# A change to a kernel

A Trainium2 kernel in raw Bass. Each change is traced through the code before it is run; then its result is given, and at the end why.

## The inputs

From the reference program:

~~~python
D_MODEL = 1024
BATCH = 1
SEQ = 512
DEPTH = 1
CHUNK = 64
Q_BLOCK = 128
N_MEM = 256
EPS = 1e-6
SB_HD = 128
SB_HEADS = D_MODEL // SB_HD
SB_W = SB_HEADS * SB_HD
ML_HEADS = 4
ML_HD = D_MODEL // ML_HEADS
ML_W = ML_HEADS * ML_HD
X_HEADS = 4
X_HD = D_MODEL // X_HEADS
X_W = X_HEADS * X_HD
CONV_W = 4
D_FF = 4 * D_MODEL
N_BRANCH = 3
IN_SIZES = (SB_W, SB_W, SB_W, ML_W, ML_W, ML_W, ML_W, ML_HEADS, ML_HEADS, X_W, N_BRANCH * D_MODEL)
IN_SPLITS = tuple(int(v) for v in np.cumsum(IN_SIZES)[:-1])
N_IN = int(sum(IN_SIZES))
GRID_W = 64
CTX_LEN = 256
N_BRANCH_2 = 4
MIX_WIDTH = D_MODEL // N_BRANCH_2
POOL_WINDOWS = (2, 4, 8, 16)
POOL_GROUPS = len(POOL_WINDOWS)
FNET_GROUPS = 4
HYENA_ORDER = 2
HYENA_BANDS = 16
HYENA_POS_DIM = 1 + 2 * HYENA_BANDS
HYENA_FILTER_HIDDEN = 64
HYENA_DECAY_TARGET = 1e-2
HYENA_FAST_DECAY = 0.3
HYENA_SLOW_DECAY = 1.5
HYENA_DECAY_SHIFT = 0.05
SHORT_CONV = 3
NA_HEAD_DIM = 64
NA_HEADS = MIX_WIDTH // NA_HEAD_DIM
NA_WIN_H = 8
def setup_inputs(seed=0):
    out = dict(first_inputs(seed))
    for name, value in second_inputs(seed + 1).items():
        if name != "x":
            out[name + "_2"] = value
    return out
def setup_inputs(seed=0):
    import zlib
    import numpy as np
    out = dict(_drawn_inputs(seed))
    spreads = {}
    factors = {'g_mix': 4.226,
     'b_gate': 8.0,
     'conv_b': 64.0,
     'ml_norm_g': 8.0,
     'g_mem': 8.0,
     'q_norm_g': 8.0,
     'k_norm_g': 8.0,
     'g_mlp': 3.335,
     'ctx_2': 6.533,
     'c_ctx_2': 3.08,
     'b_mod_2': 8.0,
     'norm1_g_2': 8.0,
     'norm2_g_2': 40.668,
     'pool_scale_2': 59.437,
     'hyena_conv_b_2': 29.659,
     'hyena_filt_w1_2': 6.187,
     'hyena_filt_b1_2': 8.0,
     'hyena_filt_w2_2': 5.972,
     'hyena_filt_b2_2': 8.0,
     'hyena_filt_w3_2': 5.218,
     'hyena_filt_b3_2': 39.774,
     'hyena_freq_2': 8.0,
     'na_rpb_2': 200.0,
     'ffn_conv_b_2': 200.0,
     'final_norm_g_2': 25.722}
    for name, (base, spread) in spreads.items():
        noise = np.random.default_rng([zlib.crc32(name.encode()), seed]).standard_normal(out[name].shape)
        drawn = base * np.exp(spread * noise) if base else spread * noise
        out[name] = jnp.asarray(drawn.astype(out[name].dtype))
    for name, factor in factors.items():
        out[name] = (out[name] * factor).astype(out[name].dtype)
    return out
~~~

## The kernel

This version passes the check below. Parts that the changes do not touch are left out, as marked.

~~~python
from contextlib import ExitStack
import numpy as np
import concourse.bass as bass
from concourse import mybir
F32 = mybir.dt.float32
F32R = mybir.dt.float32r
ALU = mybir.AluOpType
ACT = mybir.ActivationFunctionType
AX = mybir.AxisListType.X
P = 128
D = 1024
KT = D // P
S = 512
TT = S // P
# ... lines 15 to 19 left out
X_HEADS, X_HD = 4, 256
FF_TILES = 4 * D // P
# ... lines 22 to 77 left out
    def do(self, emit, *waits, counter=None):
        counter = counter or self.counter
        loop = self.prog.loop
        event = self.prog.count(counter)
        for w in waits:
            if isinstance(w, Last) and w.pending and w.event is not None:
                loop.heads.setdefault(self, []).append(w.event)
            elif loop and isinstance(w, Event) and w.loop is not loop:
                loop.heads.setdefault(self, []).append(w)
        if loop:
            waits = [w for w in waits if isinstance(w, Last) or w.loop is loop]
        def step(e, j):
            newest = {}
            for w in waits:
                back = 0
                if isinstance(w, Last):
                    if w.pending:
                        if w.name not in w.pending.marks:
                            continue
                        back, w = 1, w.pending.marks[w.name]
                    elif w.event is None:
                        continue
                    else:
                        w = w.event
                value, at = w.value(j, loop, back), w.reached(loop, back)
                if w.counter not in newest or at > newest[w.counter][0]:
                    newest[w.counter] = at, value
            for c, (_, value) in newest.items():
                if not isinstance(value, int) or value > 0:
                    e.wait_ge(c.sem, value)
            emit(e, j).then_inc(counter.sem, counter.step)
        (loop.bodies.setdefault(self, []) if loop else self.steps).append(step)
        return event
# ... lines 111 to 124 left out
    def mark(self, name, event):
        (self.loop.marks if self.loop else self.marks)[name] = event
        return event
    def last(self, name):
        if self.loop is None:
            return Last(self.marks.get(name))
        if name in self.loop.marks:
            return Last(self.loop.marks[name])
        return Last(self.marks.get(name), pending=self.loop, name=name)
# ... lines 134 to 161 left out
class Machine:
# ... lines 163 to 175 left out
    def place(self, name, kib, shape, dtype=F32):
        return self.nc.alloc_sbuf_tensor_at(name, shape, dtype, offset=self.base + int(kib * 1024))
# ... lines 178 to 234 left out
    def bank_free(self, b):
        return self.prog.last(f"bank{b} free")
    def free_bank(self, b, event):
        self.prog.mark(f"bank{b} free", event)
    def product_tile(self, b, hi, lo, *waits, cols=S, later=None):
# ... lines 240 to 247 left out
        return self.take(mm, self.bank_free(b), *waits, later=later)
    def before_group(self):
        self.split_high(self.prog.chunk + LEAD)
    def product_group(self, hi, lo, ready, cols=S):
        c, slots = self.prog.chunk, [(self.prog.chunk + i) % SLOTS for i in range(4)]
        self.prog.chunk += 4
        waits = [Event(self.lo_split, c + i + 1) for i in range(4)] + [self.bank_free(b) for b in slots]
# ... lines 255 to 270 left out
    def product_rows(self, banks, hi, lo, k0, nk, width, total_k, *waits, later=None):
# ... lines 272 to 281 left out
        if k0 == 0:
            waits = (*waits, *(self.bank_free(b) for b in banks))
# ... lines 284 to 287 left out
def program(nc, t):
# ... lines 289 to 291 left out
    prog, last, mark, place, bank = m.prog, m.prog.last, m.prog.mark, m.place, m.bank
# ... lines 293 to 314 left out
    class Norm:
# ... lines 316 to 323 left out
        def add(self):
            k, a = self.squared.pop(0)
            q = self.sq[k % len(self.sq)]
            self.sum = pe.do(lambda e, j: e.matmul(bank[self.bank][:, 0:self.n], ones, q[:], start=(k == 0), stop=(k == KT - 1)),
                             a, got_consts, m.bank_free(self.bank))
            mark(f"{self.name} sq{k % len(self.sq)} read", self.sum)
        def root(self):
            n, r = self.n, self.r
            a = act.do(lambda e, j: e.activation(r[:], bank[self.bank][:, 0:n], ACT.Sqrt, bias=epsc, scale=1.0 / D), self.sum, eps_set)
# ... lines 333 to 350 left out
        def tiles(self, hi, lo, gain, shift, *waits, after={}, ks=range(KT)):
            events, low = [], None
            for k in ks:
                following = self.tile(k, hi, lo, gain, shift, *waits)
                if low:
                    events.append(low())
                low = following
                for step in after.get(k, ()):
                    step()
            return events + [low()]
    cin = cols[:, COL_AT["c"]:COL_AT["c"] + 16].rearrange("p (w k) -> p k w", w=2)
    cact, csg = (small[:, i:i + 16].rearrange("p (k w) -> p k w", w=2) for i in (184, 200))
    a = act.do(lambda e, j: e.activation(csg, cin, ACT.Sigmoid), got_cols)
    x = dve.do(lambda e, j: e.tensor_tensor(cact, csg, cin, ALU.mult), a)
    a = act.do(lambda e, j: e.activation(crhs[:, :, 0:2], cact, ACT.Copy), x)
    c_ready = dve.do(lambda e, j: e.tensor_tensor(crhs[:, :, 2:4], cact, crhs[:, :, 0:2].bitcast(F32), ALU.subtract), a)
    def mod_pair(b, row, at, *waits, later=None):
        for c in range(2):
            def mm(e, j, whi, wlo, c=c):
                for n in range(4):
                    k, w = 4 * c + n, slice(n * 256, (n + 1) * 256)
                    e.matmul(bank[b][0:4, 0:256], crhs[:, k, :], whi[:, w], start=(k == 0), stop=False, skip_group_check=True)
                    i = e.matmul(bank[b][0:2, 0:256], crhs[:, k, 0:2], wlo[:, w], start=False, stop=(k == KT - 1), skip_group_check=True)
                return i
            used = m.take(mm, c_ready, *([m.bank_free(b)] if c == 0 else []), later=later)
        made = []
        def copy():
            made.append(dve.do(lambda e, j: e.tensor_copy(row[0:4, :], bank[b][0:4, 0:256]), used, last("mod row read"), *waits))
        def turn():
            def both(e, j):
                for i in range(2):
                    ins = e.matmul(bank[b][:, 256 + 4 * i:260 + 4 * i], row[:, i * P:(i + 1) * P], ident[:, 0:4], start=True, stop=True)
                return ins
            made.append(mark("mod row read", pe.do(both, made[0], got_consts)))
        def add():
            m.free_bank(b, dve.do(lambda e, j: e.tensor_reduce(mod[:, bass.ds(at(j), 2), :], bank[b][:, 256:264].rearrange("p (t s w) -> p t w s", t=2, s=2),
                                                               AX, ALU.add), made[1]))
        return copy, turn, add
    def run_all(steps):
        for step in steps:
            step()
        steps.clear()
    def raw_tile(b, dst, *waits, on_act=None):
        w = m.product_tile(b, hhi, hlo, h_ready, later=on_act)
        store = lambda: m.free_bank(b, act.do(lambda e, j: e.activation(dst(j), bank[b][:], ACT.Copy), w, *waits))
        if on_act is None:
            store()
        else:
            on_act.append(store)
    def dve_now():
        return Event(dve.counter, dve.counter.n)
    def act_now():
        return Event(act.counter, act.counter.n)
    def pe_now():
        return Event(pe.counter, pe.counter.n)
    def used_now():
        return Event(m.used, m.used.n)
    norm = Norm("norm_mix", x0, S, 136)
    m.before_group()
    for k in range(KT):
        norm.square(k, got_x[k // 2])
        norm.add()
    norm.root()
    h_tiles = norm.tiles(hhi, hlo, lambda k: col("g_mix", k), None)
    h_ready = h_tiles[-1]
    q = place("sb_q", 104, [P, KT, S])
    k_ = place("sb_k", 120, [P, KT, S])
    v = place("sb_v", 136, [P, TT, D])
    yhi, ylo = place("sb_yhi", 104, [P, KT, S], F32R), place("sb_ylo", 120, [P, KT, S], F32R)
    spl = place("sb_sp", 152, [P, 1280])
    att = place("sb_att", 157, [P, 1280])
    tmp = place("sb_tmp", 162, [P, 1280])
    tm2 = place("sb_tm2", 167, [P, 1280])
    def tiles_to(dst, scale, hi, lo, base=0, cols_=S, count=SLOTS):
        for u in range(count):
            b = prog.chunk % 4
            w = m.product_tile(b, hi, lo, h_ready, cols=cols_)
            ev = act.do(lambda e, j, u=u, b=b: e.activation(dst[:, j * SLOTS + (u + base), 0:cols_], bank[b][:, 0:cols_], ACT.Copy, scale=scale), w)
            m.free_bank(b, ev)
    def rows_to(hi, lo, width, toks, store):
        nk = CHUNK // width
        for k0 in range(0, KT, nk):
            w = m.product_rows(list(range(toks)), hi, lo, k0, nk, width, KT, h_ready)
        for tt in range(toks):
            m.free_bank(tt, store(tt, bank[tt][:, 0:width], w))
    for u, (b, w) in enumerate(m.product_group(hhi, hlo, h_tiles)):
        m.free_bank(b, act.do(lambda e, j, u=u, b=b: e.activation(q[:, u, :], bank[b][:], ACT.Copy, scale=SB_HD ** -0.5), w, h_ready))
    tiles_to(q, SB_HD ** -0.5, hhi, hlo, base=4)
    prog.loop_of(2, SLOTS, lambda: tiles_to(k_, 1.0, hhi, hlo))
    prog.loop_of(2, SLOTS, lambda: rows_to(hhi, hlo, 512, TT, lambda tt, ps, w: act.do(
        lambda e, j: e.activation(v[:, tt, bass.ds(j * 512, 512)], ps, ACT.Copy), w)))
    sb_in = act_now()
    CUT = [0, 512, 896, 1152, 1280]
    mo = place("ml_o", 190.5, [P, KT, S])
    kst = place("sb_kst", 172, [P, S])
    vst = place("sb_vst", 174, [P, TT, P])
    def span(c):
        return slice(CUT[c], CUT[c + 1])
# ... lines 449 to 459 stand in the diff
        for c in range(TT):
            a = act.do(lambda e, j, c=c: e.activation(tmp[:, span(c)], bank[4 + c][:, 0:S - P * c], ACT.Abs), z, last("sb tmp read"))
        a = act.do(lambda e, j: e.activation(tmp[:], tmp[:], ACT.Exp, scale=-1.0), a)
        a = act.do(lambda e, j: e.activation(tmp[:], tmp[:], ACT.Ln, bias=1.0), a)
        run_all(on_act)
        for c in range(TT):
            s1 = dve.do(lambda e, j, c=c: e.scalar_tensor_tensor(spl[:, span(c)], bank[4 + c][:, 0:S - P * c], 0.0, tmp[:, span(c)],
                                                                 ALU.max, ALU.add), a, last("sb spl read"))
        mark("sb tmp read", s1)
        for c in range(TT):
            s2 = dve.do(lambda e, j, c=c: e.tensor_tensor(spl[:, diag(c)], spl[:, diag(c)], C["keep_before"], ALU.mult), s1, got_consts)
        for c in range(TT):
            def sums(e, j, c=c):
                out = bank[4 + c]
                e.matmul(out[:, 0:P], ident, C["hide_not_before"], start=False, stop=False, skip_group_check=True)
                for jj in range(c, TT):
                    i = e.matmul(out[:, (jj - c) * P:S - P * c], C["neg_lower"] if jj == c else C["neg_ones"], spl[:, span(jj)],
                                 start=False, stop=(jj == TT - 1), skip_group_check=True)
                return i
            r = pe.do(sums, s2)
# ... lines 480 to 486 stand in the diff
            y = pe.do(lambda e, j, c=c: e.matmul(bank[3][:, c * P:S], vst[:, c, :], att[:, span(c)], start=(c == 0), stop=(c == TT - 1),
                                                 skip_group_check=True), x, vs, m.bank_free(3))
        turn()
        mark("sb vst read", y)
        run_all(on_act)
        mark("sb att read", y)
# ... lines 493 to 498 stand in the diff
        def body():
            for u in range(SLOTS):
                b, half = prog.chunk % 4, u % 2
                g = act.do(lambda e, j, u=u, half=half: e.activation(sig[half][:], raw[:, j * SLOTS + u, :], ACT.Sigmoid, bias=bias(j * SLOTS + u)),
                           raw_in, y_ready, last(f"sig{half} read"))
                w = m.product_tile(b, bhi, blo, y_ready)
                if first:
                    x = dve.do(lambda e, j, b=b, u=u, half=half: e.tensor_tensor(resid[:, j * SLOTS + u, :], bank[b][:], sig[half][:], ALU.mult), w, g)
                    m.free_bank(b, x)
                else:
                    x = dve.do(lambda e, j, b=b, half=half: e.tensor_tensor(prod[:], bank[b][:], sig[half][:], ALU.mult), w, g, last("prod read"))
                    m.free_bank(b, x)
                    mark("prod read", dve.do(lambda e, j, u=u: e.tensor_tensor(resid[:, j * SLOTS + u, :], resid[:, j * SLOTS + u, :], prod[:], ALU.add), x))
                mark(f"sig{half} read", x)
        prog.loop_of(2, SLOTS, body)
    def colj(name, i):
        return cols[:, bass.ds(i + COL_AT[name], 1)]
    stored_gates(True, resid, yhi, ylo, lambda i: colj("b_gate", i))
    sb_done = used_now()
    mqk = place("ml_qk", 104, [P, 2 * KT, S])
    mq, mk = mqk[:, 0:KT, :], mqk[:, KT:2 * KT, :]
    hm = place("ml_hm", 120, [P, ML_HEADS, TT, ML_HD])
    mv = place("ml_v", 136, [P, TT, ML_HEADS, ML_HD + 1])
    wgt = place("ml_w", 152.25, [P, 1280])
    pmat = place("ml_p", 157.25, [P, 1280])
    kst2 = place("ml_kst", 162.25, [P, 2, S])
    r_i, r_f, r_t, r_a = (place(n, at, [P, S]) for n, at in (("ml_i", 174.5), ("ml_f", 166.25), ("ml_t", 176.5), ("ml_a", 178.5)))
    pad = [place(f"ml_pad{i}", 152.25 + 2.25 * i, [P, S + 3]) for i in range(2)]
    acc = [place(f"ml_acc{i}", 156.75 + 2 * i, [P, S]) for i in range(2)]
    csig = [place(f"ml_csig{i}", 160.75 + 2 * i, [P, S]) for i in range(2)]
    selst = place("ml_sel", 168.25, [P, P])
    dg = place("ml_dg", 168.75, [P, TT, P])
    sqst = [place(f"ml_sq{i}", 170.75 + i, [P, ML_HD]) for i in range(2)]
    mgate = place("ml_gate", 174.5, [P, KT, S])
    hst = place("ml_hst", 152.25, [P, TT, ML_HD])
    rows = [place(f"ml_row{i}", 156.25 + 2 * i, [P, S]) for i in range(2)]
    ml_sig = [place(f"ml_sig{i}", 162.25 + 2 * i, [P, S]) for i in range(2)], place("ml_prod", 166.25, [P, S])
    mhi, mlo = place("ml_yhi", 104, [P, KT, S], F32R), place("ml_ylo", 136, [P, KT, S], F32R)
    for i in range(2):
        zero = dve.do(lambda e, j, i=i: e.memset(pad[i][:, 0:3], 0.0), sb_done)
    onescol = dve.do(lambda e, j: e.memset(mv[:, :, :, ML_HD:ML_HD + 1], 1.0), sb_done)
    bi = prog.chunk % 4
    wi = m.product_tile(bi, hhi, hlo, h_ready)
    bf = prog.chunk % 4
    wf = m.product_tile(bf, hhi, hlo, h_ready)
    f1 = act.do(lambda e, j: e.activation(r_f[:], bank[bf][:], ACT.Identity, bias=col("b_f")), wf, sb_done)
    i1 = act.do(lambda e, j: e.activation(r_i[:], bank[bi][:], ACT.Identity, bias=col("b_i")), wi, sb_done)
    m.free_bank(bi, i1)
    m.free_bank(bf, f1)
    a = act.do(lambda e, j: e.activation(r_t[:], r_f[:], ACT.Abs), f1, i1)
    a = act.do(lambda e, j: e.activation(r_t[:], r_t[:], ACT.Exp, scale=-1.0), a)
    a = act.do(lambda e, j: e.activation(r_t[:], r_t[:], ACT.Ln, bias=1.0), a)
    x = dve.do(lambda e, j: e.scalar_tensor_tensor(r_f[:], r_f[:], 0.0, r_t[:], ALU.min, ALU.subtract), a)
    x1 = dve.do(lambda e, j: e.memset(r_a[:], 1.0), sb_done)
    x = dve.do(lambda e, j: e.tensor_tensor_scan(r_t[:], r_a[:], r_f[:], 0.0, ALU.mult, ALU.add), x, x1)
    x = dve.do(lambda e, j: e.tensor_tensor(r_i[:], r_i[:], r_t[:], ALU.subtract), x)
    x = dve.do(lambda e, j: e.tensor_tensor_scan(r_f[:], r_a[:], r_i[:], 0.0, ALU.mult, ALU.max), x)
# ... lines 556 to 589 left out
    for tt in range(TT):
        ta = pe.do(lambda e, j, tt=tt: e.transpose(bank[4][:, tt * P:(tt + 1) * P], r_i[:, tt * P:(tt + 1) * P], ident), gate_rows, m.bank_free(4))
        tg = pe.do(lambda e, j, tt=tt: e.transpose(bank[5][:, tt * P:(tt + 1) * P], r_t[:, tt * P:(tt + 1) * P], ident), gate_rows, m.bank_free(5))
# ... lines 593 to 600 left out
    def ml_head():
        sl = dve.do(lambda e, j: e.tensor_copy(selst[:], consts[:, j + CONSTS.index("sel0"), :]), last("selst read"))
        ks = dve.do(lambda e, j: e.tensor_copy(kst2[:], mk[:, bass.ds(j * 2, 2), :]), conv_done, last("ml kst read"))
        mx = pe.do(lambda e, j: e.matmul(bank[3][:], selst[:], r_f[:], start=True, stop=True), sl, ml_in, m.bank_free(3))
        mark("selst read", mx)
        for c in range(TT):
# ... lines 607 to 611 left out
            sc = pe.do(scores, ks, m.bank_free(4 + c))
        mark("ml kst read", sc)
        on_act = []
        for k in range(2):
            raw_tile(k, lambda j, k=k: mgate[:, j * 2 + k, :], rows_in, on_act=on_act)
# ... lines 617 to 630 left out
        run_all(on_act)
        for i in range(TT):
# ... lines 633 to 641 left out
            a = act.do(lambda e, j, i=i: e.activation(hm[:, j, i, :], bank[4 + i][:, 0:ML_HD], ACT.Copy, scale=rden[:, i:i + 1]), d, ks)
# ... lines 643 to 645 left out
        copy, turn, add = mod_pair(2, mod_row, lambda j: j * 2 + 16, later=on_act)
        run_all(on_act)
        copy()
# ... lines 649 to 658 left out
    def ml_out():
        pairs = [mod_pair(i, mod_row, lambda j, i=i: j * 4 + (24 + 2 * i)) for i in range(2)]
        for hh in range(2):
# ... lines 662 to 665 left out
            for c in range(2):
# ... lines 667 to 671 left out
                tr = pe.do(turn, x, m.bank_free(b))
# ... lines 673 to 686 left out
    xv = place("x_v", 136, [P, MT, D])
# ... lines 688 to 692 left out
    xvst = place("x_vst", 184, [P, MT, X_HD])
# ... lines 694 to 701 left out
    for h in range(X_HEADS):
        for k in range(2):
            b = 2 * (h % 2) + k
            raw_tile(b, lambda j, i=2 * h + k: xq[:, i, :], ml_done)
            squared = act.do(lambda e, j, k=k, b=b, h=h: e.activation(xsq[h % 2][:, k, :], bank[b][:], ACT.Square), last(f"xsq{h % 2} read"))
            m.free_bank(b, squared)
        copy, turn, add = mod_pair(4, mod_row_x, lambda j, h=h: 32 + 2 * h, ml_done, row_zero)
# ... lines 709 to 713 left out
            norm.root()
        copy()
        def columns(e, j, h=h):
            for tt in range(TT):
                for k in range(2):
                    i = e.matmul(bank[5][:, tt:tt + 1], xsq[h % 2][:, k, tt * P:(tt + 1) * P], ones[:, 0:1], start=(k == 0), stop=(k == 1))
            return i
        c = mark(f"xsq{h % 2} read", pe.do(columns, squared, m.bank_free(5)))
        m.free_bank(5, act.do(lambda e, j, h=h: e.activation(small[:, 68 + 4 * h:72 + 4 * h], bank[5][:, 0:TT], ACT.Sqrt, bias=epsc, scale=1.0 / X_HD), c))
        turn()
        add()
    m.before_group()
    mem_tiles = norm.tiles(memhi, memlo, lambda k: col("g_mem", k), None, ml_done)
    mem_ready = mem_tiles[-1]
    gqk = small[:, 64:66]
    x = dve.do(lambda e, j: e.tensor_tensor(gqk, cols[:, COL_AT["q_norm_g"]:COL_AT["q_norm_g"] + 2],
                                            cols[:, COL_AT["k_norm_g"]:COL_AT["k_norm_g"] + 2], ALU.mult))
    gqk_set = dve.do(lambda e, j: e.tensor_scalar(gqk, gqk, X_HD ** -0.5, None, ALU.mult), x)
    group = m.product_group(memhi, memlo, mem_tiles, cols=M)
    for i in range(KT):
        b, w = group[i] if i < 4 else (prog.chunk % 4, m.product_tile(prog.chunk % 4, memhi, memlo, mem_ready, cols=M))
        stored = act.do(lambda e, j, i=i, b=b: e.activation(xk[:, i, :], bank[b][:, 0:M], ACT.Copy), w, ml_done)
        m.free_bank(b, stored)
    def key_norm(h):
        a = act.do(lambda e, j: e.activation(xsqk[:], xk[:, 2 * h:2 * h + 2, :], ACT.Square), stored, last("xsqk read"))
        def over_head(e, j):
            for k in range(2):
                i = e.matmul(bank[4][:, 0:M], ones, xsqk[:, k, :], start=(k == 0), stop=(k == 1))
            return i
        s_ = mark("xsqk read", pe.do(over_head, a, m.bank_free(4)))
        a = act.do(lambda e, j: e.activation(xr[:, 0:M], bank[4][:, 0:M], ACT.Sqrt, bias=epsc, scale=1.0 / X_HD), s_, last("xr read"))
        m.free_bank(4, a)
        x = dve.do(lambda e, j: e.reciprocal(xr[:, 0:M], xr[:, 0:M]), a)
        for k in range(2):
            x = dve.do(lambda e, j, k=k: e.scalar_tensor_tensor(xk[:, 2 * h + k, :], xk[:, 2 * h + k, :], gqk[:, k:k + 1], xr[:, 0:M],
                                                                ALU.mult, ALU.mult), x, gqk_set)
        mark("xr read", x)
    for half in range(2):
        for k0 in range(0, KT, 2):
            w = m.product_rows([2 * half, 2 * half + 1], memhi, memlo, k0, 2, 512, KT, mem_ready)
            if k0 % 4 == 0:
                key_norm(2 * half + k0 // 4)
        for tt in range(MT):
            b = 2 * half + tt
            m.free_bank(b, act.do(lambda e, j, tt=tt, b=b, half=half: e.activation(xv[:, tt, half * 512:(half + 1) * 512], bank[b][:], ACT.Copy), w, ml_done))
    mem_done = used_now()
    xgate = place("x_gate", 104, [P, KT, S])
    rq_set = dve.do(lambda e, j: e.reciprocal(small[:, 68:84], small[:, 68:84]), act_now())
    mxs, nb, rsum, rinv = small[:, 84:88], small[:, 88:92], small[:, 92:96], small[:, 96:100]
    def x_head():
        qs = dve.do(lambda e, j: e.tensor_copy(xqst[:], xq[:, bass.ds(j * 2, 2), :]), rq_set, last("xqst read"))
        vs = dve.do(lambda e, j: e.tensor_copy(xvst[:], xv[:, :, bass.ds(j * X_HD, X_HD)]), last("xvst read"))
        for tt in range(TT):
            def logits(e, j, tt=tt):
                for k in range(2):
                    i = e.matmul(bank[4 + tt][:, 0:M], xqst[:, k, tt * P:(tt + 1) * P], xk[:, j * 2 + k, :], start=(k == 0), stop=(k == 1))
                return i
            lg = pe.do(logits, qs, m.bank_free(4 + tt))
# ... lines 772 to 779 stand in the diff
            a = act.do(lambda e, j, tt=tt: e.activation(xp[:, tt, :], bank[4 + tt][:, 0:M], ACT.Exp, bias=nb[:, tt:tt + 1],
                                                        scale=small[:, bass.ds(j * 4 + (68 + tt), 1)], accum_out=rsum[:, tt:tt + 1]), x, last("xp read"))
            m.free_bank(4 + tt, a)
        mark("nb read", a)
        run_all(on_act)
        x = dve.do(lambda e, j: e.reciprocal(rinv, rsum), a)
        for tt in range(TT):
            x2 = dve.do(lambda e, j, tt=tt: e.tensor_scalar(xp[:, tt, :], xp[:, tt, :], rinv[:, tt:tt + 1], None, ALU.mult), x)
        for mt in range(MT):
            def turn(e, j, mt=mt):
                for tt in range(TT):
                    i = e.transpose(bank[4 + mt][:, tt * P:(tt + 1) * P], xp[:, tt, mt * P:(mt + 1) * P], ident)
                return i
            tr = pe.do(turn, x2, m.bank_free(4 + mt))
            a = act.do(lambda e, j, mt=mt: e.activation(xpt[:, mt, :], bank[4 + mt][:], ACT.Copy), tr, last("xpt read"))
# ... lines 795 to 800 stand in the diff
                    i = e.matmul(bank[6 + c][:], xvst[:, mt, c * P:(c + 1) * P], xpt[:, mt, :], start=(mt == 0), stop=(mt == MT - 1))
# ... lines 802 to 811 stand in the diff
    stored_gates(False, xgate, xhi, xlo, lambda i: colj("b_gate", i + 16))
    x_done = used_now()
    mixhi, mixlo = place("mixhi", 104, [P, KT, S], F32R), place("mixlo", 120, [P, KT, S], F32R)
    m.before_group()
    gated = dve_now()
    mix_tiles = [m.split(lambda j, k=k: mixhi[:, k, :], lambda j, k=k: mixlo[:, k, :], lambda j, k=k: resid[:, k, :], gated, x_done) for k in range(KT)]
    mix_ready = mix_tiles[-1]
    got_x = m.fetch("in_x_again", resid[:], t["xT"], mix_ready)
    gsc = small[:, 100:148]
    x = dve_now()
    for w in range(2):
        x = dve.do(lambda e, j, w=w: e.tensor_tensor(mod[:, :, w], mod[:, :, w], cols[:, COL_AT["b_mod"]:COL_AT["b_mod"] + 48], ALU.add), x)
    SH1, SC1, G1, SH2, SC2, G2 = range(0, 48, 8)
    for at, which, gain, scale in ((0, 0, "norm1_g", SC1), (8, 1, "norm1_g", SC1), (16, 0, "norm2_g", SC2)):
        mod_ready = dve.do(lambda e, j, at=at, which=which, gain=gain, scale=scale: e.scalar_tensor_tensor(
            gsc[:, at:at + 8], mod[:, scale:scale + 8, which], 1.0, cols[:, COL_AT[gain]:COL_AT[gain] + 8], ALU.add, ALU.mult), x)
    ctx = place("ctx", 136, [P, KT, M])
    chi, clo = place("ctxhi", 144, [P, KT, M], F32R), place("ctxlo", 152, [P, KT, M], F32R)
    kctx = place("kctx", 198.25, [P, 2, M])
    vctx = place("vctx", 200.25, [P, MT, MIX])
    got_ctx = m.fetch("in_ctx", ctx[:], t["ctxT"], x_done, dve_now(), act_now())
    ctx_norm, norm = Norm("norm_ctx", ctx, M, 160, sums=6), Norm("norm_mlp", resid, S, 164)
    group = m.product_group(mixhi, mixlo, mix_tiles)
    for i in range(KT):
        if i < 4:
            b, w = group[i]
        else:
            b = prog.chunk % 4
            w = m.product_tile(b, mixhi, mixlo, mix_ready)
        if i in (1, 2):
            for k in range(4 * (i - 1), 4 * i):
                ctx_norm.square(k, got_ctx)
                ctx_norm.add()
        x = dve.do(lambda e, j, i=i, b=b: e.tensor_tensor(resid[:, i, :], bank[b][:], resid[:, i, :], ALU.add), w, got_x)
        m.free_bank(b, x)
        if i:
            norm.add()
        norm.square(i, x)
        if i == 2:
            ctx_norm.root()
        elif 3 <= i < 7:
            ctx_tiles = ctx_norm.tiles(chi, clo, lambda k: gsc[:, 8 + k:9 + k], lambda k: mod[:, SH1 + k, 1:2], mod_ready,
                                       ks=(2 * (i - 3), 2 * (i - 3) + 1))
    norm.add()
    out_done = used_now()
    norm.root()
    splits, stores, ctx_banks = [], [], (2, 3)
    for b in range(2):
        w = m.product_tile(b, chi, clo, ctx_tiles[-1], cols=M, later=splits)
        stores.append(lambda b=b, w=w: m.free_bank(b, act.do(lambda e, j: e.activation(kctx[:, b, :], bank[b][:, 0:M], ACT.Copy), w)))
    for k0 in (0, 4):
        w = m.product_rows(ctx_banks, chi, clo, k0, 4, MIX, KT, ctx_tiles[-1], later=splits)
    for tt, b in enumerate(ctx_banks):
        stores.append(lambda tt=tt, b=b, w=w: m.free_bank(b, act.do(lambda e, j: e.activation(vctx[:, tt, :], bank[b][:, 0:MIX], ACT.Copy), w)))
    splits[0]()
    h_tiles = norm.tiles(hhi, hlo, lambda k: col("g_mlp", k), None, out_done,
                         after={0: [splits[1]], 1: [stores[0]], 2: [splits[2]], 3: [stores[1], splits[3]], 4: [m.before_group], 5: stores[2:]})
    h_ready = h_tiles[-1]
# ... lines 870 to 885 left out
    def down(hi, lo, nk, ready, finish, beside=()):
        for n in range(nk // 2):
# ... lines 888 to 895 left out
            w = m.take(mm, ready, *([m.bank_free(o) for o in range(4)] if n == 0 else []))
# ... lines 897 to 950 left out
    def filters(made):
        p1 = pe.do(lambda e, j: e.matmul(bank[4][0:64, :], fw1[:], feats[:], start=True, stop=True), got_f[0], got_f[1], m.bank_free(4))
        s1 = sine(fh1[:], bank[4][0:64, :], cols[0:64, COL_AT["filt_b1"]:COL_AT["filt_b1"] + 1], p1)
        yield
        p2 = pe.do(lambda e, j: e.matmul(bank[5][0:64, :], fw2[:], fh1[:], start=True, stop=True), s1, got_f[2], m.bank_free(5))
# ... lines 956 to 959 left out
        def absolute_sum(tt, ready):
            for half in range(2):
                b = 6 + half
                n = pe.do(lambda e, j, half=half, b=b: e.matmul(bank[b][:], ones, fabs[:, half * 512:(half + 1) * 512],
                                                                start=(tt == 0), stop=(tt == TT - 1)), ready, *([m.bank_free(b)] if tt == 0 else []))
            mark("fabs read", n)
            return n
        for tt in range(TT):
            for half in range(2):
                b = 4 + half
                p3 = pe.do(lambda e, j, tt=tt, half=half, b=b: e.matmul(bank[b][:], fh2[:, tt * P:(tt + 1) * P], fw3[:, half * 512:(half + 1) * 512],
                                                                        start=True, stop=True), s2, one_row, got_f[3], m.bank_free(b))
# ... lines 972 to 1000 left out
        made.extend((split_done, norm_done))
    def spectrum(dst, hi, lo):
        for n in range(2):
# ... lines 1004 to 1011 left out
            w = m.take(mm, sd, *[m.bank_free(2 * n + f) for f in range(2)])
# ... lines 1013 to 1016 left out
    h_tiles = norm.tiles(hhi, hlo, lambda k: gsc[:, k:k + 1], lambda k: mod[:, SH1 + k, 0:1], ff_done)
# ... lines 1018 to 1027 left out
    def pooling(i, stored):
# ... lines 1029 to 1052 left out
        y = pe.do(lambda e, j: e.matmul(bank[4 + i][:], pw[:, i, :], counts[:], start=True, stop=True), x, got_pw, m.bank_free(4 + i))
# ... lines 1054 to 1068 left out
    made = []
    filter_steps = filters(made)
# ... lines 1071 to 1097 left out
        m.free_bank(tt, act.do(lambda e, j, tt=tt: e.activation(nv[:, tt, :], bank[tt][:, 0:MIX], ACT.Copy), w))
    pj_done = act_now()
    sd, kn_set = made
# ... lines 1101 to 1112 left out
    for tt in range(TT):
        for i in range(2):
            y = pe.do(lambda e, j, tt=tt, i=i: e.matmul(bank[4 + tt][:, i * 256:(i + 1) * 256], pj[:, FNET + i, tt * P:(tt + 1) * P], cs64[:],
                                                        start=(i == 0), stop=(i == 1), skip_group_check=True), pj_done, got_cs, m.bank_free(4 + tt))
# ... lines 1117 to 1121 left out
    def position_chunk(s, n, parts, ready, later=None):
# ... lines 1123 to 1131 left out
        return m.take(mm, ready, *([m.bank_free(0), m.bank_free(1)] if s == n == 0 else []), later=later)
# ... lines 1133 to 1155 left out
    def hyena_order():
        turned = []
        for i, b in enumerate((2, 0)):
# ... lines 1159 to 1162 left out
            turned.append(pe.do(turn, mix_in, last("hyena z made"), m.bank_free(b)))
# ... lines 1164 to 1170 left out
        for dst in (zc, zs):
            on_act, used = [], []
            for n in range(2):
                def mm(e, j, whi, wlo, n=n):
                    for f in range(2):
                        for k in range(TT):
                            w = slice((f * TT + k) * P, (f * TT + k + 1) * P)
                            out = bank[n][:, f * MIX:(f + 1) * MIX]
                            e.matmul(out, whi[:, w], zh[:, k, :], start=(k == 0), stop=False, skip_group_check=True)
                            e.matmul(out, whi[:, w], zl[:, k, :], start=False, stop=False, skip_group_check=True)
                            ins = e.matmul(out, wlo[:, w], zh[:, k, :], start=False, stop=(k == TT - 1), skip_group_check=True)
                    return ins
                used.append(m.take(mm, z_ready, m.bank_free(n), later=on_act))
# ... lines 1184 to 1187 left out
            run_all(on_act)
# ... lines 1189 to 1205 left out
        on_act = []
        for n in range(2):
            position_chunk(0, n, part(ych, ycl), ready, on_act)
        yield
        run_all(on_act)
        ready = product(zc, ks_, zs, kr, ALU.add, ysh, ysl, ys)
        yield
        for n in range(2):
            w_out = position_chunk(1, n, part(ysh, ysl), ready, on_act)
            yield
            run_all(on_act)
# ... lines 1217 to 1224 left out
        mark("hyena z made", x)
# ... lines 1226 to 1229 left out
    def mixers():
# ... lines 1231 to 1233 left out
        def scores(hh, tq, qs):
            q = qz[hh][tq % 2]
            s1 = pe.do(lambda e, j: e.matmul(bank[4][:], q[:], pj[:, j + NK, :], start=True, stop=True), qs, m.bank_free(4))
            s2 = pe.do(lambda e, j: e.matmul(bank[5][:, 0:M], q[:], kctx[:, j, :], start=True, stop=True), qs, m.bank_free(5))
# ... lines 1238 to 1255 left out
        def outputs(hh, tq, probs):
            ph, at = slice(64 * hh, 64 * hh + 64), slice(tq * P, (tq + 1) * P)
            for b, k0, nk in ((6, 0, TT), (7, TT, MT)):
# ... lines 1259 to 1262 left out
                tr = pe.do(turn, probs, m.bank_free(b))
# ... lines 1264 to 1268 left out
        def weighted(hh, tq, staged):
            ph, at = slice(64 * hh, 64 * hh + 64), slice(tq * P, (tq + 1) * P)
            def out(e, j):
                for k in range(TT + MT):
                    ins = e.matmul(bank[3][ph, at], nvst[:, k, :], prt[:, k, :], start=(k == 0), stop=(k == TT + MT - 1), skip_group_check=True)
                return ins
            y = pe.do(out, staged, m.bank_free(3))
# ... lines 1276 to 1303 left out
    gs = [place(f"gate{b}", 138 + 2 * b, [P, S]) for b in range(GATES2)]
    mg, mp = place("mg", 146, [P, S]), place("mgp", 148, [P, S])
    na_done = act_now()
    def merge_tiles():
        for u in range(4):
            for b in range(GATES2):
                w = m.product_tile(b, hhi, hlo, h_ready)
                g = act.do(lambda e, j, b=b: e.activation(gs[b][:], bank[b][:], ACT.Sigmoid), w, y_ready, last(f"gate{b} read"))
# ... lines 1312 to 1320 left out
            w = m.take(mm, y_ready, *[m.bank_free(4 + b) for b in range(GATES2)])
# ... lines 1322 to 1324 left out
            for b in range(1, GATES2):
                x = dve.do(lambda e, j, b=b: e.tensor_tensor(mp[:], bank[4 + b][:], gs[b][:], ALU.mult), x)
                m.free_bank(4 + b, x)
                mark(f"gate{b} read", x)
# ... lines 1329 to 1332 left out
    def gated_add(gate, i, b, w):
        return dve.do(lambda e, j: e.scalar_tensor_tensor(resid[:, i, :], bank[b][:], mod[:, gate + i, 0:1], resid[:, i, :], ALU.mult, ALU.add), w)
# ... lines 1335 to 1346 left out
    h_tiles = norm.tiles(hhi, hlo, lambda k: gsc[:, 16 + k:17 + k], lambda k: mod[:, SH2 + k, 0:1], merged)
# ... lines 1348 to 1396 left out
        norm.add()
    done = used_now()
    result = place("result", 112, [P, KT, S])
    norm.root()
    stored = []
    for k in range(0, KT, 2):
        for kk in (k, k + 1):
            x = dve.do(lambda e, j, kk=kk: e.scalar_tensor_tensor(result[:, kk, :], resid[:, kk, :], col("final_g", kk), norm.r[:], ALU.mult, ALU.mult),
                       norm.rr, done)
        stored.append(m.fetch(f"out_done{k}", t["out"][:, k:k + 2, :], result[:, k:k + 2, :], x))
    m.load_chunks(m.total)
    assert prog.chunk == m.total, (prog.chunk, m.total)
    with nc.Block() as block:
        block.tensor(pe.run)
        block.scalar(act.run)
        block.vector(dve.run)
        block.gpsimd(pool.run)
        @block.sync
        def _(e):
            sp.run(e)
            for out in stored:
                e.wait_ge(out.counter.sem, 16)
def stream_plan():
    plan = []
    full = list(range(KT))
    def tiles(w, first, n, ks=full):
        for i in range(n):
            plan.append((w, ks, first + i * P, P))
    def rows(w, first, width, n, k_tiles=KT):
        nk = CHUNK // width
        for i in range(n):
            for k0 in range(0, k_tiles, nk):
                plan.append((w, list(range(k0, k0 + nk)), first + i * width, width))
    sbq, sbk, sbv, mq, mk, mv, mo = (i * D for i in range(7))
    mi = 7 * D
    xq = mi + 2 * ML_HEADS
    gate = xq + D
    tiles("w_in", sbq, 8)
    tiles("w_in", sbk, 8)
    rows("w_in", sbv, 512, 2)
    for h in range(SB_HEADS):
        tiles("w_in", gate + h * P, 1)
        tiles("w_in", mo + h * P, 1)
        rows("w_mod", h * 256, 256, 1)
    tiles("w_sb_proj", 0, 8)
    tiles("w_i", 0, 1)
    tiles("w_f", 0, 1)
    rows("w_in", mv, 512, 2)
    tiles("w_in", mq, 8)
    tiles("w_in", mk, 8)
    for h in range(ML_HEADS):
        tiles("w_in", gate + D + h * ML_HD, 2)
        rows("w_mod", 16 * P + h * 256, 256, 1)
    rows("w_mod", 24 * P, 256, 4)
    tiles("w_ml_proj", 0, 8)
    for h in range(X_HEADS):
        tiles("w_in", xq + h * X_HD, 2)
        rows("w_mod", 32 * P + h * 256, 256, 1)
# ... lines 1455 to 1462 stand in the diff
    tiles("w_in_2", k_at, 2)
    rows("w_in_2", k_at + MIX, MIX, 1)
    for half in range(2):
        tiles("w_ff1", half * 2 * D, 16)
        for g in range(2):
            for n in range(FF_TILES // 4):
                k = half * (FF_TILES // 2) + 2 * n
                plan.append(("w_ff2", [k, k + 1], g * 512, 512))
    tiles("w_in_2", 0, 14)
    rows("w_in_2", k_at + MIX, MIX, 1)
    for mat in ("cos0", "sin0"):
        for n in range(2):
            plan.append((mat, "pairs", 2 * n, P))
    for mat in ("fcos", "fsin"):
        rows(mat, 0, 512, 1, TT)
    for order in range(2):
        for mat in ("cos1", "sin1"):
            for n in range(2):
                plan.append((mat, "pairs", 2 * n, P))
        for mat in ("cos1", "sin1"):
            rows(mat, 0, 512, 1, TT)
    for i in range(KT):
        for b in range(GATES2):
            tiles("w_in_2", 8 * MIX + b * D + i * P, 1)
        plan.append(("w_branch", full, i * P, P))
    tiles("w_out_2", 0, 8)
    for i in range(FFN_TILES):
        tiles("w_up", FFN + i * P, 1)
        tiles("w_up", i * P, 1)
    for g in range(2):
        for n in range(FFN_TILES // 2):
            plan.append(("w_down", [2 * n, 2 * n + 1], g * 512, 512))
    return plan
def shape_constants():
    f = np.float32
    r = np.arange(P)
    before = (r[:, None] < r[None, :])
    sel = [np.where(r[:, None] == h, -1.0, 0.0) * np.ones((1, P)) for h in range(ML_HEADS)]
    consts = [np.eye(P), np.ones((P, P)), -np.ones((P, P)), np.where(r[:, None] >= r[None, :], -1.0, 0.0),
              np.where(before, 1.0, 0.0), np.where(before, 0.0, NEG), np.where(r[:, None] <= r[None, :], 0.0, NEG), *sel]
    out = {"consts": np.stack(consts, 1).astype(f)}
    n = np.arange(S)
    for name, a, b in (("0", 0.0, 0.5), ("1", 0.5, 0.5)):
        arg = 2 * np.pi * (n[:, None] + a) * (n[None, :] + b) / (2 * S)
        out["cos" + name], out["sin" + name] = np.cos(arg).astype(f), np.sin(arg).astype(f)
    arg = 2 * np.pi * (n[:, None] * n[None, :] % S) / S
    out["fcos"], out["fsin"] = np.cos(arg).astype(f), (-np.sin(arg)).astype(f)
    g = np.arange(64)
    arg = 2 * np.pi * (g[:, None] * g[None, :] % 64) / 64
    two = lambda a: np.kron(np.eye(2), a)
    out["cs64"] = (np.concatenate([two(np.cos(arg)), two(np.sin(arg))], 1) / np.sqrt(S * 64.0)).astype(f)
    win = np.array([2, 4, 8, 16])
    lo, hi = np.clip(n[None] - win[:, None] // 2, 0, S), np.clip(n[None] - win[:, None] // 2 + win[:, None], 0, S)
    out["pool_counts"] = np.repeat(1.0 / (hi - lo), 64, axis=0).reshape(2, P, S).astype(f)
    t = np.linspace(0.0, 1.0, S, dtype=f)[:, None]
    bands = np.linspace(1e-4, 15, 16, dtype=f)[None, :]
    ang = (f(2.0 * np.pi / S) * n.astype(f)[:, None] * bands).astype(f)
    out["feats"] = np.ascontiguousarray(np.concatenate([t, np.cos(ang), -np.sin(ang)], 1).T).astype(f)
# ... lines 1521 to 1527 left out
def kernel(**inputs):
# ... lines 1529 to 1551 left out
    gates_at = 7 * D
    w_i, w_f = np.zeros((D, P), f), np.zeros((D, P), f)
    w_i[:, :ML_HEADS] = a["w_in"][0][:, gates_at:gates_at + ML_HEADS]
    w_f[:, :ML_HEADS] = a["w_in"][0][:, gates_at + ML_HEADS:gates_at + 2 * ML_HEADS]
    mats = {"w_i": w_i, "w_f": w_f, "w_in_2": a["w_in_2"][0], "w_out_2": a["w_out_2"][0], "w_mod": a["w_mod_2"][0],
            "w_branch": a["w_branch_2"][0].reshape(GATES2 * MIX, D), "w_up": a["ffn_w_up_2"][0], "w_down": a["ffn_w_down_2"][0],
            **{n: a[n][0] for n in ("w_in", "w_mem_kv", "w_sb_proj", "w_ml_proj", "w_x_proj", "w_out", "w_ff1", "w_ff2")},
# ... lines 1559 to 1561 left out
    for dst, (name, ks, first, width) in zip(stream, plan):
        w = mats[name]
        if ks == "pairs":
            block = w.reshape(TT, P, TT, P)[:, :, first:first + 2].transpose(1, 2, 0, 3)
        else:
            block = w[ks[0] * P:(ks[-1] + 1) * P, first:first + width].reshape(len(ks), P, width).transpose(1, 0, 2)
# ... lines 1568 to 1589 left out
    return np.ascontiguousarray(out.transpose(2, 1, 0)).reshape(1, S, D)
~~~

## The check

Each version is built for the chip and then run in the instruction-level simulator with its race detector on. The run must end, and the outputs must be finite and agree with the reference within bounds. A version can fail by a data race, a semaphore race, a deadlock, NaN or inf, wrong values, a read of memory that it has not written, or a refusal by the build. The simulator fills memory that was never written with NaN and refuses most reads of bytes that still belong to an earlier tile. The race detector takes semaphore waits and drains, with what follows from them, as order. Queue order serves between TensorE's matmuls and transposes, except in the row-tile case below; on another engine it does not order a compute instruction's write after an earlier compute instruction's read, whatever the distance. It also counts as data races, when nothing orders them, two engines on one PSUM bank and 32-partition quadrant, reads included; two matmuls from different row tiles of one tiling mode into one bank and quadrant; and two Pool instructions in which different Q7 cores both read or both write the same 16 partitions, the cores being counted from each operand's start partition. A wait on an engine's compute instruction covers its earlier compute instructions. Most reads of SBUF or PSUM bytes last written under another tensor's name are refused, padding included.

## Change 1, to the kernel above

~~~diff
--- before.py
+++ after.py
@@ -449,11 +449,10 @@
     def diag(c):
         return slice(CUT[c], CUT[c] + P)
     def sb_head():
-        ks = dve.do(lambda e, j: e.tensor_copy(kst[:], k_[:, j, :]), sb_in, last("sb kst read"))
         vs = dve.do(lambda e, j: e.tensor_copy(vst[:], v[:, :, bass.ds(j * P, P)]), sb_in, last("sb vst read"))
         for c in range(TT):
             z = pe.do(lambda e, j, c=c: e.matmul(bank[4 + c][:, 0:S - P * c], kst[:, c * P:(c + 1) * P], q[:, j, c * P:S],
-                                                 start=True, stop=False, skip_group_check=True), ks, m.bank_free(4 + c))
+                                                 start=True, stop=False, skip_group_check=True), last("sb kst made"), m.bank_free(4 + c))
         on_act = []
         raw_tile(0, lambda j: resid[:, j, :], on_act=on_act)
         raw_tile(1, lambda j: mo[:, j, :], on_act=on_act)
@@ -480,7 +479,7 @@
             x = act.do(lambda e, j, c=c: e.activation(att[:, span(c)], bank[4 + c][:, 0:S - P * c], ACT.Exp), r, last("sb att read"))
             m.free_bank(4 + c, x)
         mark("sb spl read", r)
-        mark("sb kst read", r)
+        mark("sb kst made", dve.do(lambda e, j: e.tensor_copy(kst[:], k_ahead[:, j, :]), r))
         copy, turn, add = mod_pair(2, mod_row_sb, lambda j: j * 2, later=on_act)
         copy()
         for c in range(TT):
@@ -493,6 +492,8 @@
         m.free_bank(3, m.split(lambda j: yhi[:, j, :], lambda j: ylo[:, j, :], lambda j: bank[3][:], y))
         add()
     dve.do(lambda e, j: e.memset(mod_row_sb[:], 0.0))
+    k_ahead = place("sb_k_ahead", 122, [P, KT, S])
+    mark("sb kst made", dve.do(lambda e, j: e.tensor_copy(kst[:], k_[:, 0, :]), sb_in))
     prog.loop_of(SB_HEADS, SLOTS, sb_head)
     def stored_gates(first, raw, bhi, blo, bias, sig=sig, prod=prod):
         y_ready, raw_in = dve_now(), act_now()
@@ -772,8 +773,7 @@
             x = dve.do(lambda e, j, tt=tt: e.tensor_reduce(mxs[:, tt:tt + 1], bank[4 + tt][:, 0:M], AX, ALU.max), lg, last("mxs read"))
         mark("xqst read", lg)
         on_act = []
-        for k in range(2):
-            raw_tile(k, lambda j, k=k: xgate[:, j * 2 + k, :], mem_done, on_act=on_act)
+        raw_tile(0, lambda j: xgate[:, j * 2, :], mem_done, on_act=on_act)
         x = dve.do(lambda e, j: e.scalar_tensor_tensor(nb, mxs, -1.0, small[:, bass.ds(j * 4 + 68, 4)], ALU.mult, ALU.mult), x, last("nb read"))
         mark("mxs read", x)
         for tt in range(TT):
@@ -795,6 +795,8 @@
             m.free_bank(4 + mt, a)
         mark("xp read", tr)
         copy, turn, add = mod_pair(2, mod_row_x, lambda j: j * 2 + 40, later=on_act)
+        copy()
+        run_all(on_act)
         for c in range(2):
             def out(e, j, c=c):
                 for mt in range(MT):
@@ -802,10 +804,9 @@
                 return i
             y = pe.do(out, a, vs, m.bank_free(6 + c))
             m.free_bank(6 + c, m.split(lambda j, c=c: xhi[:, j * 2 + c, :], lambda j, c=c: xlo[:, j * 2 + c, :], lambda j, c=c: bank[6 + c][:], y))
-        run_all(on_act)
-        copy()
         turn()
         add()
+        raw_tile(1, lambda j: xgate[:, j * 2 + 1, :], mem_done)
         mark("xpt read", y)
         mark("xvst read", y)
     prog.loop_of(X_HEADS, SLOTS, x_head)
@@ -1455,8 +1456,9 @@
     tiles("w_mem_kv", 0, 8)
     rows("w_mem_kv", D, 512, 2)
     for h in range(X_HEADS):
-        tiles("w_in", gate + 2 * D + h * X_HD, 2)
+        tiles("w_in", gate + 2 * D + h * X_HD, 1)
         rows("w_mod", 40 * P + h * 256, 256, 1)
+        tiles("w_in", gate + 2 * D + h * X_HD + P, 1)
     tiles("w_x_proj", 0, 8)
     tiles("w_out", 0, 8)
     k_at = MIX * 6
~~~

### Trace

1. The hunks, in order.
 - Hunk A (`sb_head` top): removes the per-trip copy of `k_[:, j, :]` into `kst`. The score matmuls now wait on `last("sb kst made")` instead of `ks`. Touches `kst`, `q`, banks 4 to 7.
 - Hunk B (`sb_head` middle): the mark "sb kst read" goes. A DVE copy `k_ahead[:, j, :]` into `kst` comes in, waiting on `r` and marked "sb kst made".
 - Hunk C (before the loop): adds `k_ahead = place("sb_k_ahead", 122, [P, KT, S])` and a first copy of `k_[:, 0, :]` into `kst`, marked.
 - Hunk D (`x_head`): only `raw_tile(0, ...)` stays early, on bank 0.
 - Hunk E (`x_head`): `copy()` and `run_all(on_act)` move ahead of the output matmuls. Touches bank 2, `mod_row_x`.
 - Hunk F (`x_head`): the old pair of calls goes, and `raw_tile(1, ...)` is issued after `add()`, on bank 1 into `xgate[:, j * 2 + 1, :]`.
 - Hunk G (`stream_plan`): per head the plan becomes one gate tile, one `w_mod` row group, one gate tile.

2. Hunk A: who gives the score matmul its order? On the first trip `last("sb kst made")` finds no mark in the loop, so `last` returns `Last(self.marks.get(name), pending=self.loop, name=name)`. The mark made in hunk C lies in `prog.marks`, so `loop.heads.setdefault(self, []).append(w.event)` puts the wait on PE before the loop. On later trips `w.pending.marks[w.name]` is the loop's own copy, with `back` 1. Trip 0 therefore waits for the pre-loop copy, trip 1 for trip 0's copy, and trip 7 for trip 6's. The wait is present on every trip.

3. Hunk B: may the new copy overwrite `kst` while PE still reads it? The copy waits on `r`, the last event of `pe.do(sums, s2)` for c = 3. That follows all four `z` matmuls on the same engine, and a wait on an engine's compute instruction covers its earlier compute instructions. The write after read is ordered. On DVE the copy follows `s2`, on which `r` depends, and comes before the `copy()` of `mod_pair`. `r` needs nothing that DVE issues after the copy, so no cycle appears in the printed lines.

4. Hunk C: are the operands and the index legal? `k_` is `place("sb_k", 120, [P, KT, S])`, with 8 rows of 512 fp32 values, or 2,048 bytes each. It covers 120 to 136 KiB from the base. `k_ahead` has the same shape at 122, so it covers 122 to 138 KiB. Row j of `k_ahead` starts at 122 + 2j, and row j + 1 of `k_` starts at 120 + 2(j + 1) = 122 + 2j. The addresses agree exactly for j = 0 to 6. Row 7 lies at 136 to 138 KiB, which is the start of `v = place("sb_v", 136, ...)`. It is inside SBUF and its values would never be used by a score matmul. Both tensor_copy operands are fp32 in SBUF on all partitions, legal for VectorE.

5. Who last wrote those bytes, and under what name? The writer is `tiles_to(k_, 1.0, hhi, hlo)`, whose activation stores into `dst[:, j * SLOTS + (u + base), 0:cols_]` with `dst` being `k_`, the tensor named "sb_k". Nothing in the printed lines writes through `k_ahead`; its only use is as the source of `e.tensor_copy(kst[:], k_ahead[:, j, :])`. On trip 0 the bytes at 122 to 124 KiB were last written as "sb_k" row 1 and are read as "sb_k_ahead" row 0.

6. Is that a view, as a slice would be? `place` calls `self.nc.alloc_sbuf_tensor_at(name, shape, dtype, offset=...)`, so "sb_k_ahead" is a separate tensor under its own name. It differs from `mq, mk = mqk[:, 0:KT, :], mqk[:, KT:2 * KT, :]`, which are slices of one tensor. The check says that most reads of bytes last written under another tensor's name are refused. Thus the very first trip's copy is refused.

7. Could `ylo`, also at 120, have changed the bytes first? On trip j `m.split` writes `ylo[:, j, :]`, at 120 + 2j, late in the trip. On trip 0 that is 120 to 122 KiB, and the copy reads 122 to 124. On trip 3 the copy reads 128 to 130 while `ylo` takes 126 to 128. Values and order hold, yet the bytes read still belong to "sb_k". On trip 7 the bytes belong to "sb_v", another refusal of the same kind.

8. Does data order hold for the same read? `k_` is stored by ACT, and `sb_in = act_now()` comes after those stores. The pre-loop copy waits on `sb_in` on DVE, and the `vs` wait is lifted into DVE's loop head. No race arises there, so the read is reached with settled bytes and meets the name rule rather than the race detector.

9. Hunks D to G: do the chunks still match? `x_head` now takes gate tile, two `w_mod` chunks (`for c in range(2)`), then gate tile. The plan lists the same sequence, 1 + 2 + 1 = 4 chunks, equal to the 4 of the old order of 2 + 2. The column of the second tile is `+ P`, which is the second of the old two tiles.

10. Banks and order in `x_head`: `raw_tile(0, ...)` and `raw_tile(1, ...)` both wait on `m.bank_free(b)` through `product_tile`. The second, without `later`, stores at once, and its ACT store waits on its own `w`. The modulation still uses bank 2: `copy()` waits on `used`, `turn()` on the copy and `add()` on the turn, so that chain is kept. `copy()` before `run_all(on_act)` also stands in `sb_head`, though the body of `take` is left out and what its deferred steps hold cannot be read here. Row `j * 2 + 1` of `xgate` reaches 7 at j = 3, inside KT.

11. Weighing: hunks A, D to G give no fault in the printed lines. Hunk C's alias, read by hunk B, is met on every schedule at trip 0 of the first head loop, long before `x_head` runs. The address arithmetic is right, so on silicon the values would be right, but the check refuses bytes last written as "sb_k" and read as "sb_k_ahead". The forecast is a refused read of another tile's data.

Verdict before the run: it reads memory that it has not written, or goes out of bounds (chance of passing: 4 in 100).

### Result

The version read memory that it had not written, or went out of bounds.

~~~text
RuntimeError: Attempt to read data for sbuf tensor sb_k_ahead_91 (id: 48) accessed memory that's potentially conflicting with
  - sb_k_80 (line 177, 
~~~

## Trying a fix

Steps 5 and 6 found this: sb_k_ahead_91 (id 48) is the reader, sb_k_80 (line 177, in `place`) the conflicting tensor; the message is cut there. Step 7 adds "sb_v". One tensor must hold both, with `k_`, `v` and `k_ahead` as slices.

~~~diff
--- before.py
+++ after.py
@@ -415,6 +415,7 @@
     h_ready = h_tiles[-1]
     q = place("sb_q", 104, [P, KT, S])
-    k_ = place("sb_k", 120, [P, KT, S])
-    v = place("sb_v", 136, [P, TT, D])
+    sb_kv = place("sb_kv", 120, [P, 2 * KT * S])
+    k_ = sb_kv[:, 0:KT * S].rearrange("p (k s) -> p k s", s=S)
+    v = sb_kv[:, KT * S:2 * KT * S].rearrange("p (t d) -> p t d", d=D)
     yhi, ylo = place("sb_yhi", 104, [P, KT, S], F32R), place("sb_ylo", 120, [P, KT, S], F32R)
     spl = place("sb_sp", 152, [P, 1280])
@@ -493,5 +494,5 @@
         add()
     dve.do(lambda e, j: e.memset(mod_row_sb[:], 0.0))
-    k_ahead = place("sb_k_ahead", 122, [P, KT, S])
+    k_ahead = sb_kv[:, S:(KT + 1) * S].rearrange("p (k s) -> p k s", s=S)
     mark("sb kst made", dve.do(lambda e, j: e.tensor_copy(kst[:], k_[:, 0, :]), sb_in))
     prog.loop_of(SB_HEADS, SLOTS, sb_head)
~~~

Writes and reads now carry the name "sb_kv", over the same 120 to 152 KiB. Row 7 of `k_ahead` is the first 2 KiB of `v`, already written, and no score matmul uses it. `ylo` overwrites only key rows whose copies PE has waited for. The remaining risks are the slicing of rearranged views by `j`, and a fault in the reordered `x_head` or its left-out helpers that this refusal hid. Both weigh less than the cure. Chance of passing: 87 in 100.

The patched version passed the check.

The run confirms that one tensor with slices meets the name rule and that no second fault shows. It does not test the `x_head` hunks alone, and the patched version was not run on a chip. The patch only quiets the check: every address, instruction and wait stays the same. The early copy of the next head's keys and the split gate tiles are kept, and no order is added.

## Why change 1 failed

The rule that decides the case is in the check: most reads of bytes last written under another tensor's name are refused. Before the change, the copy in `sb_head` read `k_[:, j, :]`, the tensor through which `tiles_to` had written the rows, so writer and reader shared a name.

Only the checker objects: `k_ahead` resolves to the intended bytes, and `sb_in` puts the copy after ACT's stores. The chip was not run.

The trace in hindsight. The forecast of the trace was right. Steps 5 and 6 decided it: "Nothing in the printed lines writes through `k_ahead`", and `place` makes a separate tensor under its own name.

Step 10 rested partly on the left-out body of `take`. The failing run did not settle the doubts about `x_head`; the patched version keeps those hunks and passed, which settles them for the check only. The "sb_v" refusal that step 7 foresaw on trip 7 never showed in a run; the patched version removes its ground too, since `v` is also a slice of `sb_kv`.

To carry over. When a change adds a shifted view of an existing buffer through a new placed tensor, check under which name the bytes were last written: matching addresses do not satisfy this check, while slices of one allocation do.
